# A change to a kernel

A Trainium2 kernel in Tile. Each change is traced through the code before it is run; then its result is given, and at the end why.

## The inputs

From the reference program:

~~~python
D_MODEL = 1024
BATCH = 1
SEQ = 256
DEPTH = 1
NSA_HEADS = 16
NSA_GROUPS = 4
NSA_HPG = NSA_HEADS // NSA_GROUPS
NSA_DK = 64
NSA_DV = 64
CMP_LEN = 32
CMP_STRIDE = 16
CMP_HIDDEN = 256
SEL_BLOCK = 64
SEL_TOPK = 16
WINDOW = 512
MLA_HEADS = 8
MLA_Q_RANK = 256
MLA_KV_RANK = 128
MLA_NOPE = 64
MLA_ROPE = 32
MLA_V = 128
ROPE_THETA = 10000.0
REL_BUCKETS = 32
REL_MAX_DIST = 128
D_FF = 2816
CONV_WIDTH = 3
Q_BLOCK = 128
RMS_EPS = 1e-6
NEG_INF = -1e30
IN_SPLITS = (
    ("nsa_q", NSA_HEADS * NSA_DK),
    ("k_cmp", NSA_GROUPS * NSA_DK),
    ("v_cmp", NSA_GROUPS * NSA_DV),
    ("k_slc", NSA_GROUPS * NSA_DK),
    ("v_slc", NSA_GROUPS * NSA_DV),
    ("k_win", NSA_GROUPS * NSA_DK),
    ("v_win", NSA_GROUPS * NSA_DV),
    ("nsa_gate", NSA_HEADS * 3),
    ("mla_cq", MLA_Q_RANK),
    ("mla_ckv", MLA_KV_RANK),
    ("mla_krope", MLA_ROPE),
    ("merge_a", D_MODEL),
    ("merge_b", D_MODEL),
)
IN_COLS = sum(w for _, w in IN_SPLITS)
~~~

The reference program's inputs, by name, type and shape:

~~~text
x: float32 [1, 256, 1024]
c: float32 [1, 1024]
positions: int32 [1, 256]
rel_bias_table: float32 [32, 16]
ada_w: float32 [1, 1024, 6144]
ada_b: float32 [1, 6144]
norm_mix_g: float32 [1, 1024]
w_in: float32 [1, 1024, 5072]
cmp_pos_k: float32 [1, 32, 64]
cmp_w1_k: float32 [1, 2048, 256]
cmp_w2_k: float32 [1, 256, 64]
cmp_pos_v: float32 [1, 32, 64]
cmp_w1_v: float32 [1, 2048, 256]
cmp_w2_v: float32 [1, 256, 64]
mla_q_norm_g: float32 [1, 256]
mla_w_uq: float32 [1, 256, 768]
mla_kv_norm_g: float32 [1, 128]
mla_w_ukv: float32 [1, 128, 1536]
w_o: float32 [1, 1024, 1024]
norm_ffn_g: float32 [1, 1024]
ffn_w_gate: float32 [1, 1024, 2816]
ffn_w_up: float32 [1, 1024, 2816]
ffn_conv_w: float32 [1, 3, 2816]
ffn_conv_b: float32 [1, 2816]
ffn_w_down: float32 [1, 2816, 1024]
final_norm_g: float32 [1024]
~~~

## The kernel

This version passes the check below.

~~~python
from contextlib import ExitStack
import numpy as np
import concourse.bass as bass
import concourse.tile as tile
from concourse import bacc, mybir
from concourse.bass_utils import run_bass_kernel_spmd
F32 = mybir.dt.float32
F32R = mybir.dt.float32r
I32 = mybir.dt.int32
AF = mybir.ActivationFunctionType
ALU = mybir.AluOpType
AX = mybir.AxisListType
S, D = 256, 1024
KT = D // 128
H, G, DK = 16, 4, 64
NC = 15
MH = 8
FT = 22
SCALE = 0.125
MSCALE = 96.0 ** -0.5
BIG = 1e30
EPS = 1e-6
C_ADAB, C_GMIX, C_GFFN, C_GFIN, C_QN, C_KVN, C_CW, C_CB, C_C, C_PK, C_PV = (
    0, 48, 56, 64, 72, 74, 75, 141, 163, 171, 187)
N_PAR = 203
C_ID, C_MASK, C_VM, C_ROWV, C_IF, C_SGN = 0, 128, 512, 520, 521, 522
N_CST = 523
N_A = 14
ADA_PE = (0,)
def body(tc, a, out, dbg=None):
    nc = tc.nc
    with ExitStack() as ctx:
        cp = ctx.enter_context(tc.tile_pool(name="cp", bufs=1))
        sp = ctx.enter_context(tc.tile_pool(name="sp", bufs=25))
        st = ctx.enter_context(tc.tile_pool(name="st", bufs=3))
        tp = ctx.enter_context(tc.tile_pool(name="tp", bufs=2))
        pa = ctx.enter_context(tc.tile_pool(name="pa", bufs=2, space=bass.MemoryType.PSUM))
        dp = ctx.enter_context(tc.tile_pool(name="dp", bufs=1, space=bass.MemoryType.DRAM))
        uid = [0]
        def nm(s):
            uid[0] += 1
            return f"{s}_{uid[0]}"
        def dump(name, ap):
            if dbg is not None and name in dbg:
                nc.sync.dma_start(dbg[name], ap)
        def s4(dt, shape=(128, 4, 256)):
            return sp.tile(list(shape), dt, tag="s4", name=nm("s4"))
        class Big:
            def __init__(self, dt):
                self.t = [s4(dt), s4(dt)]
            def __getitem__(self, i):
                p, k = i[0], i[1]
                return self.t[k // 4][(p, k % 4) + tuple(i[2:])]
        big = Big
        def l4(dt, shape):
            return tp.tile(list(shape), dt, tag="L", name=nm("L"), bufs=4)
        def t1(tag, dt=F32, shape=(128, 256), bufs=2):
            return tp.tile(list(shape), dt, tag=tag, name=nm(tag), bufs=bufs)
        def t4(shape, dt=F32):
            return tp.tile(list(shape), dt, tag="t4", name=nm("t4"), bufs=2)
        def bank(tag):
            return pa.tile([128, 512], F32, tag=tag, name=nm(tag), bufs={"lg": 2, "pt": 2, "mm": 2}.get(tag, 1))
        def free(ap, dims, off=0):
            return bass.AP(tensor=ap.tensor, offset=ap.offset + off, ap=[ap.ap[0]] + [list(d) for d in dims])
        chunks, pending = [], []
        def plan(src, cols, n=1):
            chunks.append((src, cols))
        def prefetch(n):
            while chunks and len(pending) < n:
                src, cols = chunks.pop(0)
                raw = st.tile([128, cols], F32, tag="raw", name=nm("raw"), bufs=4)
                nc.sync.dma_start(raw[:], src)
                hi = st.tile([128, cols], F32R, tag="hi", name=nm("hi"))
                lo = st.tile([128, cols], F32R, tag="lo", name=nm("lo"))
                nc.scalar.activation(hi[:], raw[:], AF.Copy)
                nc.vector.tensor_tensor(lo[:], raw[:], hi[:], ALU.subtract)
                pending.append((hi, lo))
        def nextw():
            prefetch(3)
            return pending.pop(0)
        for k in range(8):
            for c in range(2):
                plan(a["wA"][k, :, c * (N_A // 2) * 128:(c + 1) * (N_A // 2) * 128], N_A // 2 * 128)
        for t in range(8 - (N_A - 8)):
            plan(a["wq"][t], 1024)
        for k in range(8):
            plan(a["wvg"][k], 560)
        for kv in range(2):
            for c in range(4):
                plan(a["cw1"][kv, c], 1024)
        for i in range(3):
            plan(a["wc"][i], 1024)
        plan(a["wkr"], 512)
        for t in range(8):
            plan(a["wm"][0, t], 1024)
        plan(a["wuk"], 512)
        plan(a["wuq"][0], 1024)
        plan(a["wuq"][1], 1024)
        plan(a["wuv"], 1024)
        for t in range(8):
            plan(a["wm"][1, t], 1024)
        for t in range(8):
            plan(a["wo"][t], 1024)
        for f in range(FT):
            plan(a["wg"][f], 1024)
            plan(a["wu"][f], 1024)
            if f > 0:
                plan(a["wd"][f - 1], 1024)
        plan(a["wd"][FT - 1], 1024)
        def mm(o, l, r, start, stop, **kw):
            nc.tensor.matmul(o, l, r, start=start, stop=stop, **kw)
        def mm3(o, wh, wl, ah, al, start, stop, **kw):
            mm(o, wh, ah, start, False, **kw)
            mm(o, wh, al, False, False, **kw)
            mm(o, wl, ah, False, stop, **kw)
        posi = t1("mi", I32, bufs=3)
        nc.scalar.dma_start(posi[:], bass.AP(tensor=a["pos"].tensor, offset=a["pos"].offset, ap=[[0, 128], [1, 256]]))
        cst = cp.tile([128, N_CST], F32, name="cst")
        nc.scalar.dma_start(cst[:], a["cst"])
        par = cp.tile([128, N_PAR], F32, name="par")
        nc.sync.dma_start(par[:], a["par"])
        xT = big(F32)
        for i in range(2):
            nc.sync.dma_start(xT.t[i][:], a["xT"][:, 4 * i:4 * i + 4, :])
        tabx = cp.tile([33, 16], F32, name="tabx")
        nc.scalar.dma_start(tabx[0:32, :], a["tab"])
        oneh = t4([33, 384])
        nc.scalar.dma_start(oneh[:], a["oneh"])
        ident = cst[:, C_ID:C_ID + 128]
        ones = cp.tile([128, 128], F32, name="ones")
        nc.vector.memset(ones[:], 1.0)
        mhalf = cp.tile([128, 2], F32, name="mhalf")
        nc.vector.memset(mhalf[:], -0.5)
        w2k = cp.tile([128, 2, 2, 64], F32, name="w2k")
        w2v = cp.tile([128, 2, 64], F32, name="w2v")
        def rstd_of(tiles, width):
            ps = bank("ms")
            sqs = []
            for i, t in enumerate(tiles):
                sq = t1("sq")
                nc.scalar.activation(sq[:], t, AF.Square)
                for tt in range(2):
                    mm(ps[:, tt:tt + 1], sq[:, tt * 128:tt * 128 + 128], ones[:, 0:1],
                       i == 0 and tt == 0, i == len(tiles) - 1, skip_group_check=True)
            v = tp.tile([128, 4], F32, tag="rv", name=nm("rv"))
            nc.vector.tensor_scalar(v[:, 0:2], ps[:, 0:2], 1.0 / width, EPS, ALU.mult, ALU.add)
            nc.gpsimd.tensor_tensor(v[:, 2:4], v[:, 0:2], mhalf[:], ALU.pow)
            dg = t1("sq")
            for tt in range(2):
                nc.vector.tensor_scalar(dg[:, tt * 128:tt * 128 + 128], ident, v[:, 2 + tt:3 + tt], None, ALU.mult)
            pb = bank("ms")
            mm(pb[:, 0:256], ones[:], dg[:], True, True)
            return pb[:, 0:256]
        posf = t1("mi", bufs=3)
        nc.vector.tensor_copy(posf[:], posi[:])
        trig = cp.tile([128, 2, 256], F32, name="trig")
        ang = t1("mi", bufs=3)
        nc.vector.tensor_scalar(ang[:], posf[:], cst[:, C_IF:C_IF + 1], None, ALU.mult)
        MAGIC = 12582912.0
        PIC = 3.1415925
        t2pi = 2 * np.pi
        cws = []
        for bits in (6, 14, 22):
            c = np.floor(t2pi * 2.0 ** bits) / 2.0 ** bits
            cws.append(c)
            t2pi -= c
        cws.append(t2pi)
        for i, off in ((0, 0.25), (1, 0.0)):
            kk, rr = t1("mi", bufs=3), t1("mi", bufs=3)
            nc.vector.tensor_scalar(kk[:], ang[:], float(np.float32(1 / (2 * np.pi))), off, ALU.mult, ALU.add)
            nc.vector.tensor_scalar(kk[:], kk[:], MAGIC, None, ALU.add)
            nc.vector.tensor_scalar(kk[:], kk[:], -MAGIC, None, ALU.add)
            for n, c in enumerate(cws):
                nc.vector.scalar_tensor_tensor(rr[:], kk[:], -float(np.float32(c)), (ang if n == 0 else rr)[:],
                                               ALU.mult, ALU.add)
            if i == 0:
                nc.vector.tensor_scalar(rr[:], rr[:], float(np.float32(np.pi / 2)), None, ALU.add)
            nc.vector.tensor_scalar(rr[:], rr[:], PIC, -PIC, ALU.min, ALU.max)
            if i == 0:
                nc.scalar.activation(trig[:, 0, :], rr[:], AF.Sin)
            else:
                nc.scalar.activation(trig[:, 1, :], rr[:], AF.Sin, scale=cst[:, C_SGN:C_SGN + 1])
        nc.vector.memset(tabx[32:33, :], -BIG)
        psv = bank("ms")
        mm(psv[0:16, 0:384], tabx[:], oneh[:], True, True)
        vec = t4([16, 384])
        nc.vector.tensor_scalar(vec[:], psv[0:16, 0:384], -1.0, None, ALU.mult)
        vdr = dp.tile([16, 384], F32, name="vdr")
        nc.sync.dma_start(vdr[:], vec[:])
        cond = cp.tile([128, 8], F32, name="cond")
        cth = cp.tile([128, 8], F32, name="cth")
        nc.scalar.activation(cth[:], par[:, C_C:C_C + 8], AF.Tanh, scale=0.5)
        nc.vector.scalar_tensor_tensor(cond[:], cth[:], 1.0, par[:, C_C:C_C + 8], ALU.add, ALU.mult)
        nc.vector.tensor_scalar(cond[:], cond[:], 0.5, None, ALU.mult)
        rsp = rstd_of([xT[:, k, :] for k in range(8)], D)
        rst = t1("rst", bufs=1)
        nc.scalar.activation(rst[:], rsp, AF.Copy)
        rs = rst[:]
        mod = cp.tile([128, 48], F32, name="mod")
        hh, hl = big(F32R), big(F32R)
        accA = [bank(t) for t in ("lg", "lg", "pt", "pt", "o", "mm", "mm")]
        def accp(mt):
            return accA[mt // 2][:, (mt % 2) * 256:(mt % 2) * 256 + 256]
        def modulate(k):
            ads = []
            for c in range(2):
                if k % 3 < 2:
                    ad = l4(F32, [128, 4, 256])
                else:
                    ad = st.tile([128, 4, 256], F32, tag="ad", name=nm("ad"), bufs=2)
                nc.sync.dma_start(ad[:], a["adaA"][k, :, 4 * c:4 * c + 4, :])
                ads.append(ad)
            ps = bank("ms")
            if k in ADA_PE:
                for j in range(2):
                    for i in range(8):
                        mm(ps[:, j:j + 1], ads[i // 4][:, i % 4, j * 128:(j + 1) * 128], cond[:, i:i + 1],
                           i == 0, i == 7)
            else:
                acc = [t1("mg"), t1("mg")]
                for j in range(2):
                    nc.vector.tensor_scalar(acc[j][:], ads[j][:, 0, :], cond[:, 4 * j:4 * j + 1], None, ALU.mult)
                for i in range(1, 4):
                    for j in range(2):
                        nc.vector.scalar_tensor_tensor(acc[j][:], ads[j][:, i, :], cond[:, 4 * j + i:4 * j + i + 1],
                                                       acc[j][:], ALU.mult, ALU.add)
                for j in range(2):
                    for i in range(2):
                        mm(ps[:, j:j + 1], acc[i][:, j * 128:(j + 1) * 128], ones[:, 0:1], i == 0, i == 1)
            nc.vector.tensor_tensor(free(mod[:, k:k + 1], [[8, 2]]), ps[:, 0:2],
                                    free(par[:, C_ADAB + k:C_ADAB + k + 1], [[8, 2]]), ALU.add)
            am = tp.tile([128, 1], F32, tag="am", name=nm("am"))
            nc.vector.scalar_tensor_tensor(am[:], mod[:, 8 + k:9 + k], 1.0, par[:, C_GMIX + k:C_GMIX + k + 1],
                                           ALU.add, ALU.mult)
            hf = t1("hf")
            nc.vector.scalar_tensor_tensor(hf[:], xT[:, k, :], am[:], rs, ALU.mult, ALU.mult)
            nc.scalar.activation(hh[:, k, :], hf[:], AF.Identity, bias=mod[:, k:k + 1])
            nc.vector.scalar_tensor_tensor(hl[:, k, :], hf[:], mod[:, k:k + 1], hh[:, k, :], ALU.add, ALU.subtract)
        modulate(0)
        for k in range(8):
            prefetch(3)
            if k < 7:
                modulate(k + 1)
            for c in range(2):
                w = N_A // 2
                wh, wl = nextw()
                for m in range(w):
                    mt = c * w + m
                    sl = slice(m * 128, m * 128 + 128)
                    mm3(accp(mt), wh[:, sl], wl[:, sl], hh[:, k, :], hl[:, k, :], k == 0 and mt % 2 == 0, k == 7,
                        skip_group_check=True)
        BT = [[s4(F32) for _ in range(2)] for _ in range(2)]
        vd = vdr[:]
        for i in range(4):
            nc.sync.dma_start(BT[i // 2][i % 2][:], bass.AP(tensor=vd.tensor, offset=vd.offset + i * 4 * 384,
                                                              ap=[[1, 128], [384, 4], [1, 256]]))
        def bias_view(h, qt):
            b = BT[h // 8][h % 8 // 4][:, h % 4, :]
            return free(b, [[-1, 256]], 255) if qt else free(b, [[-1, 128]], 127)
        def bias_view_c(g, qt, n):
            return free(BT[g // 2][g % 2][:, 0, :], [[256, 4], [-16, n]], 224 if qt else 96)
        KST = [s4(F32R, (128, 2, 2, 256)) for _ in range(4)]
        QST = [s4(F32R) for _ in range(4)]
        QF = big(F32)
        def q_evac(t, ps):
            nc.scalar.activation(QF[:, t, :], ps, AF.Copy, scale=-SCALE)
            for j in range(2):
                h = 2 * t + j
                q = QST[h // 4][:, h % 4, :]
                src = QF[j * 64:j * 64 + 64, t, :]
                hi = q[j * 64:j * 64 + 64, :]
                lo = q[64 - j * 64:128 - j * 64, :]
                nc.scalar.activation(hi, src, AF.Copy)
                nc.vector.tensor_tensor(lo, src, hi, ALU.subtract)
        for t in range(2, 6):
            q_evac(t, accp(8 + t))
        Bst = []
        for kv in range(2):
            bf = t4([128, 16, 4, 15])
            pcol = C_PK if kv == 0 else C_PV
            for g in range(4):
                ps = accp(kv * 2 + g // 2)
                for p_ in range(2):
                    view = free(ps[(g % 2) * 64:(g % 2) * 64 + 64, :], [[2, 16], [16, 15]], p_)
                    pview = free(par[p_ * 64:p_ * 64 + 64, pcol:pcol + 16], [[1, 16], [0, 15]])
                    nc.vector.tensor_tensor(bf[p_ * 64:p_ * 64 + 64, :, g, :], view, pview, ALU.add)
            bfv = bf[:].rearrange("p m g c -> p m (g c)")
            bs = []
            for i in range(2):
                b = s4(F32R, (128, 8, 128))
                nc.gpsimd.memset(b[:].bitcast(F32), 0.0)
                nc.scalar.activation(b[:, :, 0:60], bfv[:, 8 * i:8 * i + 8], AF.Copy)
                nc.vector.tensor_tensor(b[:, :, 64:124], bfv[:, 8 * i:8 * i + 8], b[:, :, 0:60], ALU.subtract)
                bs.append(b)
            Bst.append(bs)
        for g in range(4):
            for br in range(2):
                ps = accp(4 + br * 2 + g // 2)[(g % 2) * 64:(g % 2) * 64 + 64, :]
                kt = KST[g]
                nc.scalar.activation(kt[0:64, 0, br, :], ps, AF.Copy)
                nc.vector.tensor_tensor(kt[0:64, 1, br, :], ps, kt[0:64, 0, br, :], ALU.subtract)
                nc.vector.tensor_copy(kt[64:128, :, br, :], kt[0:64, :, br, :])
        for t in range(2):
            q_evac(t, accp(8 + t))
        def proj(width=128):
            ps = bank("mm")
            wh, wl = nextw()
            for k in range(8):
                sl = slice(k * width, (k + 1) * width)
                mm3(ps[0:width, 0:256], wh[:, sl], wl[:, sl], hh[:, k, :], hl[:, k, :], k == 0, k == 7)
            return ps[0:width, 0:256]
        for t in range(6, 8):
            q_evac(t, proj())
        VST = s4(F32, (128, 2, 2, 4, 64))
        gate = cp.tile([128, 2, 48], F32, name="gate")
        vps = [bank(t) for t in ("lg", "lg", "pt", "pt")]
        for k in range(8):
            wh, wl = nextw()
            for tt in range(2):
                for c in range(2):
                    sl = slice(c * 280, (c + 1) * 280)
                    o = vps[tt * 2 + c][:, 0:280]
                    ts_ = slice(tt * 128, tt * 128 + 128)
                    mm(o, hh[:, k, ts_], wh[:, sl], k == 0, False)
                    mm(o, hl[:, k, ts_], wh[:, sl], False, False)
                    mm(o, hh[:, k, ts_], wl[:, sl], False, k == 7)
        for tt in range(2):
            for c in range(2):
                ps = vps[tt * 2 + c]
                nc.scalar.activation(VST[:, tt, c, :, :], ps[:, 0:256].rearrange("p (g d) -> p g d", g=4), AF.Copy)
                nc.scalar.activation(gate[:, tt, c * 24:(c + 1) * 24], ps[:, 256:280], AF.Tanh, scale=0.5)
        nc.vector.tensor_scalar(gate[:], gate[:], 0.5, 0.5, ALU.mult, ALU.add)
        for i in range(2):
            nc.sync.dma_start(w2k[:, :, i, :], a["w2k"])
        nc.sync.dma_start(w2v[:], a["w2v"])
        hid = []
        for kv in range(2):
            ps = bank("ms")
            for c in range(4):
                wh, wl = nextw()
                for m4 in range(4):
                    m = c * 4 + m4
                    sl = slice(m4 * 256, m4 * 256 + 256)
                    mm(ps[0:124, 0:256], Bst[kv][m // 8][:, m % 8, 0:124], wh[:, sl], m == 0, False)
                    mm(ps[0:124, 0:256], Bst[kv][m // 8][:, m % 8, 0:124], wl[:, sl], False, m == 15)
            hs = t1("mi", bufs=3)
            nc.scalar.activation(hs[0:60, :], ps[64:124, 0:256], AF.Copy)
            nc.vector.tensor_tensor(hs[0:60, :], ps[0:60, 0:256], hs[0:60, :], ALU.add)
            u = t1("mi", bufs=3)
            nc.vector.tensor_tensor(u[0:60, :], hs[0:60, :], hs[0:60, :], ALU.mult)
            nc.vector.tensor_scalar(u[0:60, :], u[0:60, :], 0.044715, 1.0, ALU.mult, ALU.add)
            nc.vector.tensor_tensor(u[0:60, :], u[0:60, :], hs[0:60, :], ALU.mult)
            nc.scalar.activation(u[0:60, :], u[0:60, :], AF.Tanh, scale=float(np.float32(np.sqrt(2 / np.pi))))
            nc.vector.scalar_tensor_tensor(hs[0:60, :], u[0:60, :], 1.0, hs[0:60, :], ALU.add, ALU.mult)
            pt = bank("pt")
            for i in range(2):
                nc.tensor.transpose(pt[:, i * 64:i * 64 + 60], hs[0:60, i * 128:(i + 1) * 128], ident[0:60, 0:60])
            hT = t1("hT", F32, (128, 2, 60))
            nc.scalar.activation(hT[:], pt[:, 0:128].rearrange("p (k c) -> p k c", k=2)[:, :, 0:60], AF.Copy,
                                 scale=0.5)
            hid.append(hT)
        KB = cp.tile([128, 4, 2, 15], F32, name="KB")
        nc.gpsimd.memset(KB[:], 0.0)
        ps = bank("ms")
        for k in range(2):
            mm(ps[:, 0:60], w2k[:, k, :, :].rearrange("p a d -> p (a d)"), hid[0][:, k, :], k == 0, k == 1)
        for j in range(2):
            nc.vector.tensor_copy(KB[j * 64:j * 64 + 64, :, j, :],
                                  ps[j * 64:j * 64 + 64, 0:60].rearrange("p (g c) -> p g c", g=4))
        hv = t4([128, 2, 4, 4, 16])
        nc.gpsimd.memset(hv[:], 0.0)
        for k in range(2):
            nc.vector.tensor_copy(hv[:, k, :, :, 0:15], free(hid[1][:, k, :], [[15, 4], [0, 4], [1, 15]]))
        VB = s4(F32, (128, 2, 8, 64))
        vmask = cst[:, C_VM:C_VM + 8]
        for i in range(2):
            ps = bank("ms")
            for k in range(2):
                mm(ps[:, 0:64], hv[:, k, 2 * i:2 * i + 2, :, :].rearrange("p g h c -> p (g h c)"), w2v[:, k, :],
                   k == 0, k == 1)
            nc.vector.tensor_tensor(VB[:, i], free(ps[:, 0:64], [[0, 8], [1, 64]]),
                                    free(vmask, [[1, 8], [0, 64]]), ALU.mult)
        Pc = cp.tile([128, 2, 256], F32, name="Pc")
        for qt in range(2):
            n = 15 if qt else 7
            ps = bank("ms")
            for t in range(8):
                mm(ps[:, t * 30:t * 30 + 30], QF[:, t, qt * 128:qt * 128 + 128],
                   KB[:, t // 2, :, :].rearrange("p a c -> p (a c)"), True, True)
            P = t1("mi", F32, (128, 16, 16), bufs=3)
            nc.gpsimd.memset(P[:], 0.0)
            Pn = P[:, :, 0:n]
            pv = ps[:, 0:240].rearrange("p (h c) -> p h c", h=16)
            for i in range(4):
                nc.vector.tensor_tensor(P[:, 4 * i:4 * i + 4, 0:n], pv[:, 4 * i:4 * i + 4, 0:n],
                                        bias_view_c(i, qt, n), ALU.add)
            zc = tp.tile([128, 2, 16], F32, tag="zc", name=nm("zc"))
            def bc(t):
                return free(t, [[1, 16], [0, n]])
            nc.vector.tensor_reduce(zc[:, 0, :], Pn, AX.X, ALU.min)
            nc.vector.tensor_tensor(Pn, Pn, bc(zc[:, 0, :]), ALU.subtract)
            nc.scalar.activation(Pn, Pn, AF.Exp, scale=-1.0)
            nc.vector.tensor_reduce(zc[:, 1, :], Pn, AX.X, ALU.add)
            nc.vector.reciprocal(zc[:, 1, :], zc[:, 1, :])
            nc.vector.tensor_tensor(zc[:, 1, :], zc[:, 1, :], gate[:, qt, 0:16], ALU.mult)
            if qt == 0:
                nc.vector.tensor_scalar(zc[:, 1, :], zc[:, 1, :], cst[:, C_ROWV:C_ROWV + 1], None, ALU.mult)
            nc.vector.tensor_tensor(Pn, Pn, bc(zc[:, 1, :]), ALU.mult)
            pt = bank("pt")
            for i in range(2):
                nc.tensor.transpose(pt[:, i * 128:i * 128 + 128],
                                    P[:, 8 * i:8 * i + 8, :].rearrange("p h c -> p (h c)"), ident)
            nc.scalar.activation(Pc[:, :, qt * 128:qt * 128 + 128],
                                 pt[:, 0:256].rearrange("p (i q) -> p i q", i=2), AF.Copy)
        CQ = s4(F32)
        for i in range(3):
            nc.scalar.activation(CQ[:, i, :], proj(), AF.Copy)
        pkr = proj(64)
        KR = CQ[:, 3, :]
        def rope(dst, pr, psw, cosv, sinv):
            tmp = t1("rp")
            n = pr.shape[0]
            nc.vector.tensor_tensor(dst, pr, cosv, ALU.mult)
            nc.vector.tensor_tensor(tmp[0:n, :], psw, sinv, ALU.mult)
            nc.vector.tensor_tensor(dst, dst, tmp[0:n, :], ALU.add)
        rope(KR[0:32, :], pkr[0:32, :], pkr[32:64, :], trig[0:32, 0, :], trig[32:64, 1, :])
        def ada_rest(q, chunks, state={}):
            for k in chunks:
                ad = st.tile([128, 1024], F32, tag="ad", name=nm("ad"), bufs=2)
                nc.sync.dma_start(ad[:], a["adaR"][q, k])
                if k == 0:
                    state["acc"] = t4([128, 1024])
                    nc.vector.tensor_scalar(state["acc"][:], ad[:], cond[:, 0:1], None, ALU.mult)
                else:
                    nc.vector.scalar_tensor_tensor(state["acc"][:], ad[:], cond[:, k:k + 1], state["acc"][:],
                                                   ALU.mult, ALU.add)
                if k == 7:
                    ps = bank("ms")
                    for j in range(8):
                        mm(ps[:, j:j + 1], state["acc"][:, j * 128:(j + 1) * 128], ones[:, 0:1], True, True)
                    o = 16 + 8 * q
                    nc.vector.tensor_tensor(mod[:, o:o + 8], ps[:, 0:8], par[:, C_ADAB + o:C_ADAB + o + 8], ALU.add)
        ON, TA = big(F32), big(F32)
        for t in range(8):
            g = t // 2
            O = bank("o")
            Ov = O[0:64, :].rearrange("p (j q) -> p j q", j=2)
            first = True
            for qt in range(2):
                nk = 128 * (qt + 1)
                qs = slice(qt * 128, qt * 128 + 128)
                L = l4(F32, [128, 2, 2, 256])
                sm = tp.tile([128, 16], F32, tag="sm", name=nm("sm"), bufs=4)
                for br in range(2):
                    lg = bank("lg")
                    for j in range(2):
                        h = 2 * t + j
                        i = br * 2 + j
                        lgj = lg[:, j * 256:j * 256 + 256]
                        q = QST[g][:, h % 4, qs]
                        mm(lgj, q, KST[g][:, 0, br, :], True, False)
                        mm(lgj, q, KST[g][:, 1, br, :], False, True)
                        nc.vector.tensor_tensor_reduce(
                            out=L[:, br, j, 0:nk], in0=lgj[:, 0:nk], in1=bias_view(h, qt), scale=1.0, scalar=3e38,
                            op0=ALU.add, op1=ALU.min, accum_out=sm[:, i:i + 1])
                        nc.scalar.activation(L[:, br, j, 0:nk], L[:, br, j, 0:nk], AF.Exp, scale=-1.0,
                                             bias=sm[:, i:i + 1], accum_out=sm[:, 4 + i:5 + i])
                nc.vector.reciprocal(sm[:, 8:12], sm[:, 4:8])
                nc.vector.tensor_tensor(sm[:, 12:16].rearrange("p (b j) -> p b j", b=2),
                                        sm[:, 8:12].rearrange("p (b j) -> p b j", b=2),
                                        free(gate[:, qt, 16 + 2 * t:17 + 2 * t], [[16, 2], [1, 2]]), ALU.mult)
                for br in range(2):
                    pt = bank("pt")
                    for j in range(2):
                        i = br * 2 + j
                        nc.vector.tensor_scalar(L[:, br, j, 0:nk], L[:, br, j, 0:nk], sm[:, 12 + i:13 + i], None,
                                                ALU.mult)
                        for kb in range(qt + 1):
                            nc.tensor.transpose(pt[:, (kb * 2 + j) * 128:(kb * 2 + j) * 128 + 128],
                                                L[:, br, j, kb * 128:kb * 128 + 128], ident)
                    PT = tp.tile([128, 2, 256], F32, tag="pt", name=nm("pt"), bufs=4)
                    nc.scalar.activation(PT[:, 0:qt + 1, :], pt[:, 0:nk * 2].rearrange("p (b q) -> p b q", b=qt + 1),
                                         AF.Copy)
                    for kb in range(qt + 1):
                        mm(Ov[:, :, qs], VST[:, kb, br, g, :], PT[:, kb, :].rearrange("p (j q) -> p j q", j=2),
                           first, False, skip_group_check=True)
                        first = False
            for j in range(2):
                h = 2 * t + j
                mm(Ov[:, j, :], VB[:, h // 8, h % 8, :], Pc[:, h // 8, :], False, j == 1, skip_group_check=True)
            for j in range(2):
                nc.scalar.activation(ON[j * 64:j * 64 + 64, t, :], Ov[:, j, :], AF.Copy)
        for t in range(8):
            nc.scalar.activation(TA[:, t, :], proj(), AF.Tanh, scale=0.5)
            nc.vector.scalar_tensor_tensor(ON[:, t, :], TA[:, t, :], 1.0, ON[:, t, :], ALU.add, ALU.mult)
        qr = rstd_of([CQ[:, 0, :], CQ[:, 1, :]], 256)
        CH, CL = s4(F32R, (128, 3, 256)), s4(F32R, (128, 3, 256))
        gq = tp.tile([128, 2], F32, tag="gq", name="gq", bufs=1)
        nc.vector.tensor_scalar(gq[:], par[:, C_QN:C_QN + 2], -MSCALE, None, ALU.mult)
        for i in range(2):
            nc.vector.scalar_tensor_tensor(CQ[:, i, :], CQ[:, i, :], gq[:, i:i + 1], qr, ALU.mult, ALU.mult)
        kr = rstd_of([CQ[:, 2, :]], 128)
        nc.vector.scalar_tensor_tensor(CQ[:, 2, :], CQ[:, 2, :], par[:, C_KVN:C_KVN + 1], kr, ALU.mult, ALU.mult)
        nc.scalar.activation(CH[:], CQ[:, 0:3, :], AF.Copy)
        nc.vector.tensor_tensor(CL[:], CQ[:, 0:3, :], CH[:], ALU.subtract)
        QM = [s4(F32, (96, 4, 256)) for _ in range(2)]
        KM = [s4(F32, (96, 4, 256)) for _ in range(2)]
        wh, wl = nextw()
        for i in range(2):
            nc.sync.dma_start(KM[i][64:96, :, :], free(KR[0:32, :], [[0, 4], [1, 256]]))
        for t in range(4):
            ps = bank("mm")
            sl = slice(t * 128, t * 128 + 128)
            mm3(ps[:, 0:256], wh[:, sl], wl[:, sl], CH[:, 2, :], CL[:, 2, :], True, True)
            for j in range(2):
                nc.scalar.activation(KM[t // 2][0:64, (t % 2) * 2 + j, :], ps[j * 64:j * 64 + 64, 0:256], AF.Copy)
        for i in range(2):
            wh, wl = nextw()
            ps = bank("mm")
            for c in range(2):
                for k in range(2):
                    sl = slice((4 + c * 2 + k - 4) * 128, (4 + c * 2 + k - 3) * 128)
                    mm3(ps[:, c * 256:c * 256 + 256], wh[:, sl], wl[:, sl], CH[:, k, :], CL[:, k, :], k == 0, k == 1)
            R = t1("rp")
            rope(R[:], ps[:, 0:256], ps[:, 256:512], trig[:, 0, :], trig[:, 1, :])
            for j in range(4):
                nc.sync.dma_start(QM[i][64:96, j, :], R[32 * j:32 * j + 32, :])
            for c in range(2):
                ps = bank("mm")
                for k in range(2):
                    sl = slice((4 + c * 2 + k) * 128, (5 + c * 2 + k) * 128)
                    mm3(ps[:, 0:256], wh[:, sl], wl[:, sl], CH[:, k, :], CL[:, k, :], k == 0, k == 1)
                for j in range(2):
                    nc.scalar.activation(QM[i][0:64, c * 2 + j, :], ps[j * 64:j * 64 + 64, 0:256], AF.Copy)
        Vm = [s4(F32, (128, 1024)) for _ in range(2)]
        wh, wl = nextw()
        for tt in range(2):
            for c in range(2):
                ps = bank("mm")
                sl = slice(c * 512, c * 512 + 512)
                ts_ = slice(tt * 128, tt * 128 + 128)
                mm(ps[:], CH[:, 2, ts_], wh[:, sl], True, False)
                mm(ps[:], CL[:, 2, ts_], wh[:, sl], False, False)
                mm(ps[:], CH[:, 2, ts_], wl[:, sl], False, True)
                nc.scalar.activation(Vm[tt][:, sl], ps[:], AF.Copy)
        maskq = cst[:, C_MASK:C_MASK + 384]
        YH, YL = big(F32R), big(F32R)
        for h in range(8):
            pt = bank("pt")
            L = l4(F32, [128, 2, 256])
            sm = tp.tile([128, 16], F32, tag="sm", name=nm("sm"), bufs=4)
            lg = bank("lg")
            for qt in range(2):
                nk = 128 * (qt + 1)
                lgq = lg[:, qt * 256:qt * 256 + nk]
                qs = slice(qt * 128, qt * 128 + 128)
                mm(lgq, QM[h // 4][:, h % 4, qs], KM[h // 4][:, h % 4, 0:nk], True, True)
                mv = maskq[:, 0:256] if qt else maskq[:, 128:256]
                nc.vector.tensor_tensor_reduce(
                    out=L[:, qt, 0:nk], in0=lgq, in1=mv, scale=1.0, scalar=3e38,
                    op0=ALU.add, op1=ALU.min, accum_out=sm[:, qt:qt + 1])
                nc.scalar.activation(L[:, qt, 0:nk], L[:, qt, 0:nk], AF.Exp, scale=-1.0,
                                     bias=sm[:, qt:qt + 1], accum_out=sm[:, 2 + qt:3 + qt])
            nc.vector.reciprocal(sm[:, 4:6], sm[:, 2:4])
            for qt in range(2):
                nk = 128 * (qt + 1)
                nc.vector.tensor_scalar(L[:, qt, 0:nk], L[:, qt, 0:nk], sm[:, 4 + qt:5 + qt], None, ALU.mult)
                for kb in range(qt + 1):
                    col = kb * 256 + qt * 128
                    nc.tensor.transpose(pt[:, col:col + 128], L[:, qt, kb * 128:kb * 128 + 128], ident)
            PT = tp.tile([128, 2, 256], F32, tag="pt", name=nm("pt"), bufs=4)
            nc.scalar.activation(PT[:, 0, :], pt[:, 0:256], AF.Copy)
            nc.scalar.activation(PT[:, 1, 128:256], pt[:, 384:512], AF.Copy)
            tb = t1("mg")
            nc.scalar.activation(tb[:], proj(), AF.Tanh, scale=0.5)
            po = bank("o")
            vs = slice(h * 128, h * 128 + 128)
            mm(po[:, 0:256], Vm[0][:, vs], PT[:, 0, :], True, False)
            mm(po[:, 128:256], Vm[1][:, vs], PT[:, 1, 128:256], False, True)
            nc.vector.scalar_tensor_tensor(tb[:], tb[:], 1.0, po[:, 0:256], ALU.add, ALU.mult)
            nc.vector.tensor_tensor(ON[:, h, :], ON[:, h, :], tb[:], ALU.add)
            nc.scalar.activation(YH[:, h, :], ON[:, h, :], AF.Copy)
            nc.vector.tensor_tensor(YL[:, h, :], ON[:, h, :], YH[:, h, :], ALU.subtract)
        for q in range(3):
            ada_rest(q, range(8))
        nc.vector.tensor_scalar(mod[:, 16:24], mod[:, 16:24], 0.5, None, ALU.mult)
        af = cp.tile([128, 8], F32, name="af")
        nc.vector.scalar_tensor_tensor(af[:], mod[:, 32:40], 1.0, par[:, C_GFFN:C_GFFN + 8], ALU.add, ALU.mult)
        x1 = big(F32)
        for i in range(2):
            nc.sync.dma_start(x1.t[i][:], a["xT"][:, 4 * i:4 * i + 4, :])
        for t in range(8):
            wh, wl = nextw()
            ps = bank("mm")
            for k in range(8):
                sl = slice(k * 128, k * 128 + 128)
                mm3(ps[:, 0:256], wh[:, sl], wl[:, sl], YH[:, k, :], YL[:, k, :], k == 0, k == 7)
            nc.vector.scalar_tensor_tensor(x1[:, t, :], ps[:, 0:256], mod[:, 16 + t:17 + t], x1[:, t, :],
                                           ALU.mult, ALU.add)
        rs = rstd_of([x1[:, k, :] for k in range(8)], D)
        h2h, h2l = big(F32R), big(F32R)
        for k in range(8):
            hf = t1("hf")
            nc.vector.tensor_tensor(hf[:], x1[:, k, :], rs, ALU.mult)
            nc.vector.tensor_scalar(hf[:], hf[:], af[:, k:k + 1], mod[:, 24 + k:25 + k], ALU.mult, ALU.add)
            nc.scalar.activation(h2h[:, k, :], hf[:], AF.Copy)
            nc.vector.tensor_tensor(h2l[:, k, :], hf[:], h2h[:, k, :], ALU.subtract)
        dn = [bank(t) for t in ("lg", "lg", "pt", "pt")]
        def down(f, zh, zl):
            dh, dl = nextw()
            for t in range(8):
                o = dn[t // 2][:, (t % 2) * 256:(t % 2) * 256 + 256]
                sl = slice(t * 128, t * 128 + 128)
                mm3(o, dh[:, sl], dl[:, sl], zh[:], zl[:], f == 0 and t % 2 == 0, f == FT - 1,
                    skip_group_check=True)
        pend = None
        for f in range(FT):
            gh, gl = nextw()
            pg = bank("mm")[:, 0:256]
            for k in range(8):
                sl = slice(k * 128, k * 128 + 128)
                mm3(pg, gh[:, sl], gl[:, sl], h2h[:, k, :], h2l[:, k, :], k == 0, k == 7)
            uh, ul = nextw()
            pu = bank("o" if f % 2 else "ms")[:, 0:256]
            for k in range(8):
                sl = slice(k * 128, k * 128 + 128)
                mm3(pu, uh[:, sl], ul[:, sl], h2h[:, k, :], h2l[:, k, :], k == 0, k == 7)
            gc, th = t1("hf"), t1("mg")
            cw_ = [par[:, C_CW + 3 * f + i:C_CW + 3 * f + i + 1] for i in range(3)]
            nc.scalar.activation(gc[:], pg, AF.Identity, scale=cw_[2], bias=par[:, C_CB + f:C_CB + f + 1])
            nc.vector.scalar_tensor_tensor(gc[:, 1:256], pg[:, 0:255], cw_[1], gc[:, 1:256], ALU.mult, ALU.add)
            nc.vector.scalar_tensor_tensor(gc[:, 2:256], pg[:, 0:254], cw_[0], gc[:, 2:256], ALU.mult, ALU.add)
            nc.scalar.activation(th[:], gc[:], AF.Tanh, scale=0.5)
            nc.vector.scalar_tensor_tensor(gc[:], th[:], 1.0, gc[:], ALU.add, ALU.mult)
            nc.vector.tensor_tensor(gc[:], pu, gc[:], ALU.mult)
            zh, zl = t1("zh", F32R), t1("zl", F32R)
            nc.scalar.activation(zh[:], gc[:], AF.Copy)
            nc.vector.tensor_tensor(zl[:], gc[:], zh[:], ALU.subtract)
            if pend is not None:
                down(*pend)
            pend = (f, zh, zl)
            if f < 8:
                ada_rest(3, [f])
        down(*pend)
        nc.vector.tensor_scalar(mod[:, 40:48], mod[:, 40:48], 0.5, None, ALU.mult)
        for t in range(8):
            o = dn[t // 2][:, (t % 2) * 256:(t % 2) * 256 + 256]
            nc.vector.scalar_tensor_tensor(x1[:, t, :], o, mod[:, 40 + t:41 + t], x1[:, t, :], ALU.mult, ALU.add)
        rs = rstd_of([x1[:, k, :] for k in range(8)], D)
        for k in range(8):
            nc.vector.scalar_tensor_tensor(x1[:, k, :], x1[:, k, :], par[:, C_GFIN + k:C_GFIN + k + 1], rs,
                                           ALU.mult, ALU.mult)
            nc.sync.dma_start(out[:, k, :], x1[:, k, :])
def _consts():
    c = np.zeros((128, N_CST), np.float32)
    p = np.arange(128)
    c[:, C_ID:C_ID + 128] = np.eye(128, dtype=np.float32)
    c[:, C_MASK:C_MASK + 384] = np.where(np.arange(384)[None, :] > 128 + p[:, None], BIG, 0.0)
    c[:, C_VM:C_VM + 8] = (p[:, None] // 16 == np.arange(8)[None, :])
    c[:, C_ROWV] = p >= 31
    inv = np.float32(10000.0) ** (-np.arange(0, 32, 2, dtype=np.float32) / np.float32(32))
    c[:, C_IF] = inv[p % 16]
    c[:, C_SGN] = np.where(p % 32 < 16, -1.0, 1.0)
    one = np.zeros((33, 384), np.float32)
    d = np.arange(384) - 127
    n = np.maximum(d, 0)
    ratio = np.log(np.maximum(n, 16).astype(np.float32) / np.float32(16)) / np.float32(np.log(8.0))
    large = np.minimum(16 + (ratio * np.float32(16)).astype(np.int32), 31)
    b = np.where(n < 16, n, large)
    b = np.where(d < 0, 32, b)
    one[b, np.arange(384)] = 1.0
    return c, one
def layout(inputs):
    f = {k: np.asarray(v) for k, v in inputs.items()}
    def C(x):
        return np.ascontiguousarray(x)
    r = {}
    r["xT"] = C(f["x"][0].T.reshape(8, 128, S).transpose(1, 0, 2))
    r["pos"] = C(f["positions"].reshape(1, S))
    r["tab"] = C(f["rel_bias_table"])
    def colv(v):
        return v.reshape(-1, 128).T
    cw = f["ffn_conv_w"][0].reshape(3, FT, 128).transpose(2, 1, 0).reshape(128, 66)
    def posl(v):
        return v[0].reshape(16, 128).T
    r["par"] = C(np.concatenate([
        colv(f["ada_b"][0]), colv(f["norm_mix_g"][0]), colv(f["norm_ffn_g"][0]), colv(f["final_norm_g"]),
        colv(f["mla_q_norm_g"][0]), colv(f["mla_kv_norm_g"][0]), cw, colv(f["ffn_conv_b"][0]), colv(f["c"][0]),
        posl(f["cmp_pos_k"]), posl(f["cmp_pos_v"])], axis=1))
    ada = f["ada_w"][0].reshape(8, 128, 6, 8, 128)
    r["adaA"] = C(ada[:, :, 0:2].transpose(3, 1, 0, 2, 4).reshape(8, 128, 8, 256))
    r["adaR"] = C(f["ada_w"][0].reshape(8, 128, 6, 1024)[:, :, 2:].transpose(2, 0, 1, 3))
    w = f["w_in"][0]
    o = np.cumsum([0, 1024, 256, 256, 256, 256, 256, 256, 48, 256, 128, 32, 1024, 1024])
    part = [w[:, o[i]:o[i + 1]] for i in range(13)]
    q, kc, vc, ks, vs, kw, vw, gt, cq, ckv, kr, ma, mb = part
    r["wA"] = C(np.concatenate([kc, vc, ks, kw, q[:, :768]], axis=1).reshape(8, 128, 1792))
    def mtiles(m, width=128):
        n = m.shape[1] // width
        kt = m.shape[0] // 128
        return C(m.reshape(kt, 128, n, width).transpose(2, 1, 0, 3).reshape(n, 128, kt * width))
    r["wq"] = mtiles(q[:, 768:])
    gates = gt.reshape(1024, 16, 3).transpose(0, 2, 1).reshape(1024, 48)
    vg = np.concatenate([vs, gates[:, :24], vw, gates[:, 24:]], axis=1)
    r["wvg"] = C(vg.reshape(8, 128, 560))
    r["wc"] = mtiles(np.concatenate([cq, ckv], axis=1))
    r["wkr"] = mtiles(np.concatenate([kr, kr[:, 16:], kr[:, :16]], axis=1), 64)[0]
    r["wm"] = C(np.stack([mtiles(ma), mtiles(mb)]))
    r["cw1"] = C(np.stack([f[n][0].reshape(4, 4, 128, 256).transpose(0, 2, 1, 3).reshape(4, 128, 1024)
                           for n in ("cmp_w1_k", "cmp_w1_v")]))
    r["w2k"] = C(f["cmp_w2_k"][0].reshape(2, 128, 64).transpose(1, 0, 2))
    r["w2v"] = C(f["cmp_w2_v"][0].reshape(2, 128, 64).transpose(1, 0, 2))
    uq = f["mla_w_uq"][0].reshape(256, 8, 96)
    rope = uq[:, :, 64:]
    swap = np.concatenate([uq[:, :, 80:], uq[:, :, 64:80]], axis=2)
    wuq = []
    for i in range(2):
        hs = slice(4 * i, 4 * i + 4)
        m = np.concatenate([rope[:, hs].reshape(256, 128), swap[:, hs].reshape(256, 128),
                            uq[:, hs, :64].reshape(256, 256)], axis=1)
        wuq.append(m.reshape(2, 128, 4, 128).transpose(1, 2, 0, 3).reshape(128, 1024))
    r["wuq"] = C(np.stack(wuq))
    ukv = f["mla_w_ukv"][0].reshape(128, 8, 192)
    r["wuk"] = C(ukv[:, :, :64].reshape(128, 512))
    r["wuv"] = C(ukv[:, :, 64:].reshape(128, 1024))
    r["wo"] = mtiles(f["w_o"][0])
    r["wg"] = mtiles(f["ffn_w_gate"][0])
    r["wu"] = mtiles(f["ffn_w_up"][0])
    r["wd"] = C(f["ffn_w_down"][0].reshape(FT, 128, 1024))
    r["cst"], r["oneh"] = _consts()
    return r
def build(arrays, dbg=()):
    nc = bacc.Bacc("TRN2", target_bir_lowering=False, num_devices=1)
    args = {n: nc.dram_tensor("in_" + n, v.shape, mybir.dt.from_np(v.dtype), kind="ExternalInput").ap()
            for n, v in arrays.items()}
    out = nc.dram_tensor("out", (128, 8, S), F32, kind="ExternalOutput").ap()
    d = {n: nc.dram_tensor("dbg_" + n, (128, 8, S), F32, kind="ExternalOutput").ap() for n in dbg}
    with tile.TileContext(nc) as tc:
        body(tc, args, out, d)
    return nc
def kernel(**inputs):
    arrays = layout(inputs)
    nc = build(arrays)
    r = run_bass_kernel_spmd(nc, [{"in_" + n: v for n, v in arrays.items()}], core_ids=[0])
    o = r.results[0]["out"]
    return np.ascontiguousarray(o.transpose(1, 0, 2).reshape(D, S).T).reshape(1, S, D)
~~~

## The check

Each version is built for the chip and then run in the instruction-level simulator with its race detector on. The run must end, and the outputs must be finite and agree with the reference within bounds. A version can fail by a data race, a semaphore race, a deadlock, NaN or inf, wrong values, a read of memory that it has not written, or a refusal by the build. The simulator fills memory that was never written with NaN and refuses most reads of bytes that still belong to an earlier tile. Tile gives a tile its slot at its first write; tiles of one tag take their slots in the order in which the code first writes them, while other ready work may be reordered; a deadlock over slots is found when the kernel is built. The race detector takes semaphore waits and drains, with what follows from them, as order. Queue order serves between TensorE's matmuls and transposes, except in the row-tile case below; on another engine it does not order a compute instruction's write after an earlier compute instruction's read, whatever the distance. It also counts as data races, when nothing orders them, two engines on one PSUM bank and 32-partition quadrant, reads included; two matmuls from different row tiles of one tiling mode into one bank and quadrant; and two Pool instructions in which different Q7 cores both read or both write the same 16 partitions, the cores being counted from each operand's start partition. A wait on an engine's compute instruction covers its earlier compute instructions. Most reads of SBUF or PSUM bytes last written under another tensor's name are refused, padding included.

## Change 1, to the kernel above

~~~diff
--- before.py
+++ after.py
@@ -27,6 +27,7 @@
 N_CST = 523
 N_A = 14
 ADA_PE = (0,)
+WARM = 10
 def body(tc, a, out, dbg=None):
     nc = tc.nc
     with ExitStack() as ctx:
@@ -113,35 +114,39 @@
             mm(o, wh, ah, start, False, **kw)
             mm(o, wh, al, False, False, **kw)
             mm(o, wl, ah, False, stop, **kw)
-        posi = t1("mi", I32, bufs=3)
-        nc.scalar.dma_start(posi[:], bass.AP(tensor=a["pos"].tensor, offset=a["pos"].offset, ap=[[0, 128], [1, 256]]))
-        cst = cp.tile([128, N_CST], F32, name="cst")
-        nc.scalar.dma_start(cst[:], a["cst"])
-        par = cp.tile([128, N_PAR], F32, name="par")
-        nc.sync.dma_start(par[:], a["par"])
-        xT = big(F32)
-        for i in range(2):
-            nc.sync.dma_start(xT.t[i][:], a["xT"][:, 4 * i:4 * i + 4, :])
-        tabx = cp.tile([33, 16], F32, name="tabx")
-        nc.scalar.dma_start(tabx[0:32, :], a["tab"])
-        oneh = t4([33, 384])
-        nc.scalar.dma_start(oneh[:], a["oneh"])
-        ident = cst[:, C_ID:C_ID + 128]
         ones = cp.tile([128, 128], F32, name="ones")
         nc.vector.memset(ones[:], 1.0)
+        xT = big(F32)
+        par = cp.tile([128, N_PAR], F32, name="par")
+        cst = cp.tile([128, N_CST], F32, name="cst")
+        ident = cst[:, C_ID:C_ID + 128]
+        for i in range(4):
+            nc.sync.dma_start(xT.t[i // 2][:, i % 2 * 2:i % 2 * 2 + 2, :], a["xT"][:, 2 * i:2 * i + 2, :])
+            if i == 1:
+                nc.sync.dma_start(par[:], a["par"])
+        nc.sync.dma_start(ident, a["cst"][:, C_ID:C_ID + 128])
+        warm = bank("ms")
+        for i in range(WARM):
+            mm(warm[:, 0:128], ones[:], ones[:], True, True)
+        cth = cp.tile([128, 8], F32, name="cth")
+        nc.scalar.activation(cth[:], ones[:, 0:8], AF.Tanh)
         mhalf = cp.tile([128, 2], F32, name="mhalf")
         nc.vector.memset(mhalf[:], -0.5)
         w2k = cp.tile([128, 2, 2, 64], F32, name="w2k")
         w2v = cp.tile([128, 2, 64], F32, name="w2v")
-        def rstd_of(tiles, width):
+        def rstd_of(tiles, width, pair=False):
             ps = bank("ms")
-            sqs = []
-            for i, t in enumerate(tiles):
+            n = 2 if pair else 1
+            for i in range(0, len(tiles), n):
                 sq = t1("sq")
-                nc.scalar.activation(sq[:], t, AF.Square)
+                nc.scalar.activation(sq[:], tiles[i], AF.Square)
+                if pair:
+                    sq2 = t1("hf")
+                    nc.vector.tensor_tensor(sq2[:], tiles[i + 1], tiles[i + 1], ALU.mult)
+                    nc.vector.tensor_tensor(sq[:], sq[:], sq2[:], ALU.add)
                 for tt in range(2):
                     mm(ps[:, tt:tt + 1], sq[:, tt * 128:tt * 128 + 128], ones[:, 0:1],
-                       i == 0 and tt == 0, i == len(tiles) - 1, skip_group_check=True)
+                       i == 0 and tt == 0, i == len(tiles) - n, skip_group_check=True)
             v = tp.tile([128, 4], F32, tag="rv", name=nm("rv"))
             nc.vector.tensor_scalar(v[:, 0:2], ps[:, 0:2], 1.0 / width, EPS, ALU.mult, ALU.add)
             nc.gpsimd.tensor_tensor(v[:, 2:4], v[:, 0:2], mhalf[:], ALU.pow)
@@ -151,51 +156,57 @@
             pb = bank("ms")
             mm(pb[:, 0:256], ones[:], dg[:], True, True)
             return pb[:, 0:256]
-        posf = t1("mi", bufs=3)
-        nc.vector.tensor_copy(posf[:], posi[:])
-        trig = cp.tile([128, 2, 256], F32, name="trig")
-        ang = t1("mi", bufs=3)
-        nc.vector.tensor_scalar(ang[:], posf[:], cst[:, C_IF:C_IF + 1], None, ALU.mult)
-        MAGIC = 12582912.0
-        PIC = 3.1415925
-        t2pi = 2 * np.pi
-        cws = []
-        for bits in (6, 14, 22):
-            c = np.floor(t2pi * 2.0 ** bits) / 2.0 ** bits
-            cws.append(c)
-            t2pi -= c
-        cws.append(t2pi)
-        for i, off in ((0, 0.25), (1, 0.0)):
-            kk, rr = t1("mi", bufs=3), t1("mi", bufs=3)
-            nc.vector.tensor_scalar(kk[:], ang[:], float(np.float32(1 / (2 * np.pi))), off, ALU.mult, ALU.add)
-            nc.vector.tensor_scalar(kk[:], kk[:], MAGIC, None, ALU.add)
-            nc.vector.tensor_scalar(kk[:], kk[:], -MAGIC, None, ALU.add)
-            for n, c in enumerate(cws):
-                nc.vector.scalar_tensor_tensor(rr[:], kk[:], -float(np.float32(c)), (ang if n == 0 else rr)[:],
-                                               ALU.mult, ALU.add)
-            if i == 0:
-                nc.vector.tensor_scalar(rr[:], rr[:], float(np.float32(np.pi / 2)), None, ALU.add)
-            nc.vector.tensor_scalar(rr[:], rr[:], PIC, -PIC, ALU.min, ALU.max)
-            if i == 0:
-                nc.scalar.activation(trig[:, 0, :], rr[:], AF.Sin)
-            else:
-                nc.scalar.activation(trig[:, 1, :], rr[:], AF.Sin, scale=cst[:, C_SGN:C_SGN + 1])
-        nc.vector.memset(tabx[32:33, :], -BIG)
-        psv = bank("ms")
-        mm(psv[0:16, 0:384], tabx[:], oneh[:], True, True)
-        vec = t4([16, 384])
-        nc.vector.tensor_scalar(vec[:], psv[0:16, 0:384], -1.0, None, ALU.mult)
-        vdr = dp.tile([16, 384], F32, name="vdr")
-        nc.sync.dma_start(vdr[:], vec[:])
         cond = cp.tile([128, 8], F32, name="cond")
-        cth = cp.tile([128, 8], F32, name="cth")
         nc.scalar.activation(cth[:], par[:, C_C:C_C + 8], AF.Tanh, scale=0.5)
         nc.vector.scalar_tensor_tensor(cond[:], cth[:], 1.0, par[:, C_C:C_C + 8], ALU.add, ALU.mult)
         nc.vector.tensor_scalar(cond[:], cond[:], 0.5, None, ALU.mult)
-        rsp = rstd_of([xT[:, k, :] for k in range(8)], D)
+        rsp = rstd_of([xT[:, k, :] for k in range(8)], D, True)
         rst = t1("rst", bufs=1)
         nc.scalar.activation(rst[:], rsp, AF.Copy)
-        rs = rst[:]
+        trig = cp.tile([128, 2, 256], F32, name="trig")
+        vdr = dp.tile([16, 384], F32, name="vdr")
+        def tables():
+            posi = t1("mi", I32, bufs=3)
+            nc.sync.dma_start(posi[:], bass.AP(tensor=a["pos"].tensor, offset=a["pos"].offset, ap=[[0, 128], [1, 256]]))
+            nc.sync.dma_start(cst[:, 128:], a["cst"][:, 128:])
+            posf = t1("mi", bufs=3)
+            nc.vector.tensor_copy(posf[:], posi[:])
+            ang = t1("mi", bufs=3)
+            nc.vector.tensor_scalar(ang[:], posf[:], cst[:, C_IF:C_IF + 1], None, ALU.mult)
+            MAGIC = 12582912.0
+            PIC = 3.1415925
+            t2pi = 2 * np.pi
+            cws = []
+            for bits in (6, 14, 22):
+                c = np.floor(t2pi * 2.0 ** bits) / 2.0 ** bits
+                cws.append(c)
+                t2pi -= c
+            cws.append(t2pi)
+            for i, off in ((0, 0.25), (1, 0.0)):
+                kk, rr = t1("mi", bufs=3), t1("mi", bufs=3)
+                nc.vector.tensor_scalar(kk[:], ang[:], float(np.float32(1 / (2 * np.pi))), off, ALU.mult, ALU.add)
+                nc.vector.tensor_scalar(kk[:], kk[:], MAGIC, None, ALU.add)
+                nc.vector.tensor_scalar(kk[:], kk[:], -MAGIC, None, ALU.add)
+                for n, c in enumerate(cws):
+                    nc.vector.scalar_tensor_tensor(rr[:], kk[:], -float(np.float32(c)), (ang if n == 0 else rr)[:],
+                                                   ALU.mult, ALU.add)
+                if i == 0:
+                    nc.vector.tensor_scalar(rr[:], rr[:], float(np.float32(np.pi / 2)), None, ALU.add)
+                nc.vector.tensor_scalar(rr[:], rr[:], PIC, -PIC, ALU.min, ALU.max)
+                if i == 0:
+                    nc.scalar.activation(trig[:, 0, :], rr[:], AF.Sin)
+                else:
+                    nc.scalar.activation(trig[:, 1, :], rr[:], AF.Sin, scale=cst[:, C_SGN:C_SGN + 1])
+            tabx = cp.tile([33, 16], F32, name="tabx")
+            nc.sync.dma_start(tabx[0:32, :], a["tab"])
+            oneh = t4([33, 384])
+            nc.sync.dma_start(oneh[:], a["oneh"])
+            nc.vector.memset(tabx[32:33, :], -BIG)
+            psv = bank("ms")
+            mm(psv[0:16, 0:384], tabx[:], oneh[:], True, True)
+            vec = t4([16, 384])
+            nc.vector.tensor_scalar(vec[:], psv[0:16, 0:384], -1.0, None, ALU.mult)
+            nc.sync.dma_start(vdr[:], vec[:])
         mod = cp.tile([128, 48], F32, name="mod")
         hh, hl = big(F32R), big(F32R)
         accA = [bank(t) for t in ("lg", "lg", "pt", "pt", "o", "mm", "mm")]
@@ -233,14 +244,17 @@
             nc.vector.scalar_tensor_tensor(am[:], mod[:, 8 + k:9 + k], 1.0, par[:, C_GMIX + k:C_GMIX + k + 1],
                                            ALU.add, ALU.mult)
             hf = t1("hf")
-            nc.vector.scalar_tensor_tensor(hf[:], xT[:, k, :], am[:], rs, ALU.mult, ALU.mult)
+            nc.vector.scalar_tensor_tensor(hf[:], xT[:, k, :], am[:], rst[:] if k else rsp, ALU.mult, ALU.mult)
             nc.scalar.activation(hh[:, k, :], hf[:], AF.Identity, bias=mod[:, k:k + 1])
             nc.vector.scalar_tensor_tensor(hl[:, k, :], hf[:], mod[:, k:k + 1], hh[:, k, :], ALU.add, ALU.subtract)
         modulate(0)
+        prefetch(2)
         for k in range(8):
-            prefetch(3)
             if k < 7:
                 modulate(k + 1)
+            if k == 1:
+                tables()
+            prefetch(3)
             for c in range(2):
                 w = N_A // 2
                 wh, wl = nextw()
~~~

### Trace

1. The diff, hunk by hunk.
   - Hunk 1 adds `WARM = 10`.
   - Hunk 2 moves `ones`, `xT`, `par`, `cst` and `ident`. It loads `xT` in four DMAs, loads only columns 0 to 127 of `cst` early, and adds `warm = bank("ms")` with ten matmuls. It also adds a Tanh of `ones` into `cth` and a `pair` mode for `rstd_of`, using tags `sq` and `hf`.
   - Hunk 3 moves the trig and bias-table code into `tables()`, with its DMAs on the sync queue. It calls `rstd_of(..., D, True)` and drops `rs = rst[:]`.
   - Hunk 4 makes `modulate` read `rst[:] if k else rsp`, adds `prefetch(2)` after `modulate(0)`, moves `prefetch(3)` below `modulate(k + 1)`, and calls `tables()` at k == 1.

2. `xT` loads. For i = 0..3, the tile is `xT.t[i // 2]`, its rows are `i % 2 * 2` to that plus 2, and the source is rows 2i to 2i+2. So i = 0 gives t[0] rows 0:2 from 0:2, i = 1 gives t[0] 2:4 from 2:4, and i = 3 gives t[1] 2:4 from 6:8. `Big` maps k to t[k // 4] row k % 4, which agrees, and all eight rows are written.

3. `cst` in two pieces. Who reads columns 128 and up before `tables()` writes them? Within `rstd_of` only `ident` is read, columns 0:128, loaded by `nc.sync.dma_start(ident, ...)`. `modulate` reads no `cst`. `C_IF` = 521 and `C_SGN` = 522 are read inside `tables()` after `nc.sync.dma_start(cst[:, 128:], a["cst"][:, 128:])`. `C_VM`, `C_ROWV` and `C_MASK` come after the k loop. Closed.

4. Warm matmuls. `ones` is memset to 1.0 over 128 by 128 before `mm(warm[:, 0:128], ones[:], ones[:], True, True)`. Both operands are fp32 in SBUF, and the output is 128 columns in one bank. `warm` has no reader, so its last access is the tenth matmul and the slot then frees for `ps` of `rstd_of`. Every matmul starts its own group, so its bits are no concern to the next tile: `rstd_of` begins with start at i == 0, tt == 0, which clears the bank's bits.

5. The early Tanh writes `cth[:]` from `ones[:, 0:8]`, and a second activation overwrites it from `par`. `cond` reads after the second in code order. Both writes lie on one tile, whose dependencies Tile records. Values are right.

6. `pair` mode: n = 2, i = 0, 2, 4, 6. At i = 0, `sq` = x0 squared, `sq2` = x1 squared, and their sum feeds two matmuls into columns 0 and 1. The stop test is `i == len(tiles) - n`, that is 6 == 6, the last trip. Column 1 at i = 0 has start False on a bit cleared by column 0's start, so it overwrites; later trips add. With `pair` False, n = 1 and the old form returns. Tag `hf` has two slots; each `sq2` dies at the add, so nothing is held. Closed.

7. The new read of `rsp`. `rstd_of` ends with `pb = bank("ms")`, `mm(pb[:, 0:256], ones[:], dg[:], True, True)` and `return pb[:, 0:256]`. So `rsp` is PSUM of tag `ms`. How many slots has `ms`? `bufs={"lg": 2, "pt": 2, "mm": 2}.get(tag, 1)` gives 1. Before the change the only reader of `pb` was `nc.scalar.activation(rst[:], rsp, AF.Copy)`, after which the slot was free. Now k = 0 in `modulate` reads it too. Does another `ms` tile need the slot before that read?

8. Walk of `modulate(0)`. The `ads` tiles load. Then `ps = bank("ms")`. Since 0 is in `ADA_PE`, the first write is `mm(ps[:, j:j + 1], ads[i // 4][...], cond[:, i:i + 1], i == 0, i == 7)` with j = 0, i = 0. That write must take the one `ms` slot, held by `pb` until all accessors of `pb` are done.
   - The accessors of `pb` are its matmul, the copy to `rst`, and `nc.vector.scalar_tensor_tensor(hf[:], xT[:, k, :], am[:], rst[:] if k else rsp, ...)` at k = 0.
   - That read takes `am[:]` as its scalar.
   - `am` reads `mod[:, 8 + k:9 + k]`, column 8.
   - `mod` columns 0 and 8 are written by `nc.vector.tensor_tensor(free(mod[:, k:k + 1], [[8, 2]]), ps[:, 0:2], ...)`.
   - That reads `ps`, which must first be written by the matmuls.

9. Is there an escape from the ring? `ps` write waits for release of `pb`; release waits for the `hf` read; that waits for `am`, then `mod`, then `ps`. Reordering of ready work does not help, since none of these five is ready. No other writer of `mod` column 8 exists before it. A second `ms` slot would not fit either: lg 2, pt 2, mm 2, o 1, ms 1 make 8 banks of 2 KiB, the whole 16 KiB per partition that the Trainium skill gives for PSUM. The ring is closed on every schedule.

10. The operand kind itself: `hf` takes `xT` from SBUF and `rsp` from PSUM. The Trainium skill's PSUM page allows at most one tensor input from PSUM for VectorE, and only one is present. So the legality of the instruction is not the fault; the slot is.

11. Remaining places. `tables()` runs after `modulate(2)` at k == 1. Its `psv` takes `ms` after the earlier `ps` is consumed, and its `vec` reader frees it. Tag `mi` has 3 slots: `posi`, `posf`, `ang`, then `kk` and `rr` in the first two, with `ang` live through the second trip; this fits. `t4` has two slots for `oneh` and `vec`. `vdr` is written before the `BT` loads that follow the loop, and `trig` before `rope`. Closed.

12. Prefetch. `prefetch(2)`, then at k = 0 `modulate(1)` and `prefetch(3)`: three pending in three `hi` slots. `nextw` pops one, and the next `nextw` plans a fourth, whose write waits on the first chunk's matmuls. Those need `hh` of k = 0, ahead in code and independent of the fourth. No cycle there apart from that of step 9, which already blocks `hh`.

13. Weighing. Loads, warm-up, pairing and moved tables close. The read of `rsp` after `ps` in the same single-slot tag is a certain cycle met in slot allocation, when the kernel is built. The forecast is a deadlock over the `ms` slot at `modulate(0)`, before any value is computed.

Verdict before the run: it deadlocks (chance of passing: 2 in 100).

### Result

The version deadlocked.

~~~text
DeadlockException: Deadlock detected!
Tile ms_30_162 (needed by I-163, InstMatmult from kernel.py::112) is waiting for a slot of tag 'ms' of pool 'pa' (bufs=1); all of that tag's slots are held by ms_15_140.
Tile hi_50_253 (needed by I-255, InstActivation from kernel.py::76) is waiting for a slot of tag 'hi' of pool 'st' (bufs=3); all of that tag's slots are held by hi_34_188, hi_37_194, hi_47_226.
Tile mg_55_283 (needed by I-285, InstTensorScalarPtr from kernel.py::233) is waiting for a slot of tag 'mg' of pool 'tp' (bufs=2); all of that tag's slots are held by mg_42_203, mg_43_204.
Tile raw_85_451 (needed by I-452, InstDMACopy from kernel.py::73) is waiting for a slot of tag 'raw' of pool 'st' (bufs=4); all of that tag's slots are held by raw_49_251, raw_69_344, raw_72_371, raw_82_424.
Tile L_88_478 (needed by I-479, InstDMACopy from kernel.py::222) is waiting for a slot of tag 'L' of pool 'tp' (bufs=4); all of that tag's slots are held by L_28_158, L_29_160, L_75_398, L_76_400.
Tile ad_101_558 (needed by I-559, InstDMACopy from kernel.py::222) is waiting for a slot of tag 'ad' of pool 'st' (bufs=2); all of that tag's slots are held by ad_52_278, ad_53_280.
If the tiles on a line above must be live at the same time, raise bufs= for their tag or give some of them another tag.
  line 757, in kernel: nc = build(arrays)
  line 752, in build: with tile.TileContext(nc) as tc:
~~~

## Trying a fix

Steps 8 and 9 found this fault: `ms_15_140` is `pb`, holding the one `ms` slot, and `ms_30_162` is `ps` of `modulate(0)`, whose first matmul is I-163. The later lines follow from it. Here the first `hf` is to read the SBUF copy `rst`.

~~~diff
--- before.py
+++ after.py
@@ -245,5 +245,5 @@
                                            ALU.add, ALU.mult)
             hf = t1("hf")
-            nc.vector.scalar_tensor_tensor(hf[:], xT[:, k, :], am[:], rst[:] if k else rsp, ALU.mult, ALU.mult)
+            nc.vector.scalar_tensor_tensor(hf[:], xT[:, k, :], am[:], rst[:], ALU.mult, ALU.mult)
             nc.scalar.activation(hh[:, k, :], hf[:], AF.Identity, bias=mod[:, k:k + 1])
             nc.vector.scalar_tensor_tensor(hl[:, k, :], hf[:], mod[:, k:k + 1], hh[:, k, :], ALU.add, ALU.subtract)
~~~

The copy into `rst` becomes the last access of `pb`, and it needs nothing from `modulate`, so the `ms` slot frees before the first matmul into `ps`. `rst` keeps its own slot through the loop, as in the passing kernel, and no space is added. The remaining risk is a fault hidden until now in the moved `tables()`, the two-piece load of `cst`, the paired squares or the new prefetch order; their slot counts and values close on reading. Chance of passing: 92 in 100.

The patched version passed the check.

The run confirms the cure under the check; the patched version was not run on a chip. Once `hf` reads `rst` at every k, `pb` is free after its copy, so the ring is gone and no order is added beyond what the data needs. Given up is the direct PSUM read at k = 0: the first `hf` again waits for the ScalarE copy. Pairing, warm-up, split loads and the moved `tables()` stay, none tested alone.

## Why change 1 failed

The rule that decides the case is that a tile of tag `ms` keeps the only slot until its last access has run, so no other `ms` tile can be written before then. It comes from the code's `.get(tag, 1)` and the first line of the message. Before the change `rs = rst[:]` was an SBUF copy, so the `AF.Copy` was the last access of `pb` and waited for nothing in `modulate`.

On a chip. The build stops while the instructions are being ordered, so no program exists and nothing reaches a chip.

The trace in hindsight. The forecast was right, for the real cause. Steps 7 to 9 decided it, and they hold.

Recounted: lg 2, pt 2, mm 2, o 1, ms 1 make 8 banks. The pair loop's last trip is i = 6, equal to 8 - 2. The message shows three `hi` slots held.

The runs name no fault in the loads, the pairing or `tables()`; the patched version keeps them, so the check accepts them there.

To carry over. When a change gives a tile a later last access, in SBUF or in PSUM, check whether that access depends on a later tile of the same tag, and whether the tag has a slot for that later tile while the first tile still holds its own.
